# A change to a kernel

A Trainium2 kernel in Tile. Each change is traced through the code before it is run; then its result is given, and at the end why.

## The inputs

From the reference program:

~~~python
D_MODEL = 1024
BATCH = 1
SEQ = 256
DEPTH = 2
CHUNK = 64
PLE_DIM = 256
N_BRANCH = 4
LN_EPS = 1e-5
DEEPNORM_ALPHA = (2 * DEPTH) ** 0.25
DEEPNORM_BETA = (8 * DEPTH) ** -0.25
SB_HEADS = 4
SB_HEAD_DIM = 64
SB_BLOCK = 128
SB_W = SB_HEADS * SB_HEAD_DIM
SG_GROUPS = 4
SG_GROUP_DIM = 64
SG_CHUNK = 128
SG_W = SG_GROUPS * SG_GROUP_DIM
CA_HEADS = 4
CA_HEAD_DIM = 64
CA_LEFT_CHUNKS = 8
CA_BAND = (CA_LEFT_CHUNKS + 1) * CHUNK
CA_REL_MAX = 256
CA_REL_SIZE = (CHUNK - 1) + CA_REL_MAX + 1
CA_W = CA_HEADS * CA_HEAD_DIM
SSD_HEADS = 8
SSD_HEAD_DIM = 64
SSD_GROUPS = 2
SSD_HPG = SSD_HEADS // SSD_GROUPS
SSD_STATE = 64
SSD_CONV = 4
SSD_CHUNK = CHUNK
SSD_INNER = SSD_HEADS * SSD_HEAD_DIM
SSD_CONV_DIM = SSD_INNER + 2 * SSD_GROUPS * SSD_STATE
D_FF = 2816
N_EXPERTS = 8
TOP_K = 2
D_FF_EXPERT = 3584
N_DENSE = (DEPTH + 1) // 2
N_MOE = DEPTH // 2
COLS_A = 3 * SB_W
COLS_B = 2 * SG_W
COLS_C = 3 * CA_W
COLS_D = SSD_INNER + SSD_CONV_DIM + SSD_HEADS
~~~

The reference program's inputs, by name, type and shape:

~~~text
x: float32 [1, 256, 1024]
p: float32 [2, 1, 256, 256]
w_in: float32 [2, 1024, 7432]
w_br_a: float32 [2, 256, 1024]
w_br_b: float32 [2, 256, 1024]
w_br_c: float32 [2, 256, 1024]
w_br_d: float32 [2, 512, 1024]
w_out: float32 [2, 1024, 1024]
sg_ln_g: float32 [2, 256]
sg_ln_b: float32 [2, 256]
sg_w: float32 [2, 4, 128, 128]
sg_b: float32 [2, 4, 128]
ca_rel_bias: float32 [2, 4, 320]
ssd_conv_w: float32 [2, 4, 768]
ssd_conv_b: float32 [2, 768]
ssd_dt_bias: float32 [2, 8]
ssd_a_log: float32 [2, 8]
ssd_d: float32 [2, 8]
ssd_norm_g: float32 [2, 512]
ln1_g: float32 [2, 1024]
ln1_b: float32 [2, 1024]
ffn_w_gate: float32 [1, 1024, 2816]
ffn_w_up: float32 [1, 1024, 2816]
ffn_w_down: float32 [1, 2816, 1024]
moe_router: float32 [1, 1024, 8]
moe_w_gate: float32 [1, 8, 1024, 3584]
moe_w_up: float32 [1, 8, 1024, 3584]
moe_w_down: float32 [1, 8, 3584, 1024]
ple_w_gate: float32 [2, 1024, 1024]
ple_w_proj: float32 [2, 256, 1024]
ln2_g: float32 [2, 1024]
ln2_b: float32 [2, 1024]
~~~

## The kernel

This version passes the check below. Parts that the changes do not touch are left out, as marked.

~~~python
import math
from contextlib import ExitStack
import concourse.bass as bass
import concourse.tile as tile
from concourse import mybir
from concourse._compat import with_exitstack
from concourse.masks import make_identity
F32 = mybir.dt.float32
F32R = mybir.dt.float32r
I32 = mybir.dt.int32
AF = mybir.ActivationFunctionType
ALU = mybir.AluOpType
AX = mybir.AxisListType
PSUM = bass.MemoryType.PSUM
P = 128
D = 1024
KD = D // P
DEPTH = 2
SEQ = 256
TT = SEQ // P
HD = 64
FF = 2816
NE = 8
FE = 3584
FC = 512
NCH = FE // FC
ALPHA = (2 * DEPTH) ** 0.25
EPS = 1e-5
GC = math.sqrt(2.0 / math.pi)
GA = 0.044715
NEG = -1e30
SET_ACT = "silu_and_others"
SET_EXP = "natural_log_exp_and_others"
C_CW, C_CB, C_DS, C_NG, C_DB, C_AL, NPRM = 0, 24, 30, 34, 38, 46, 54
UN = 1024
UW = 1056
RAW, RHI, RLO = 5, 5, 4
WU = 2048
WRAW, WLATE, WHI, WLO = 6, 1, 3, 3
SK, TAIL = 4, 7
D_SILU, D_MULT, D_TURN = 2, 2, 2
LEAD = NE - 1
BIG = 5
HS = P // 2
ALONE = 9
class Pair:
    def __init__(self, hi, lo):
        self.hi, self.lo = hi, lo
    def __getitem__(self, idx):
        return Pair(self.hi[idx], self.lo[idx])
    def view(self, pattern, **kw):
        return Pair(self.hi.rearrange(pattern, **kw), self.lo.rearrange(pattern, **kw))
class ActTables:
    def __init__(self, tc):
        self.tc, self.nc = tc, tc.nc
        self.pre, self.cur = None, []
    def _after(self, inst, name):
        self.tc.add_manual_dep(
            inst,
            name,
            mybir.DependencyInfo(mybir.DependencyClass.NoSync, mybir.DependencyReason.DATA),
            reason="activation table order",
        )
    def use(self, set_name):
        pre = self.nc.scalar.preload_act_table_set(set_name).ins
        for i in self.cur:
            self._after(pre, i.name)
        if self.pre is not None:
            self._after(pre, self.pre.name)
        self.pre, self.cur = pre, []
    def __call__(self, out, in_, func, **kw):
        inst = self.nc.scalar.activation(out, in_, func, **kw)
        i = inst.ins
        self._after(i, self.pre.name)
        self.cur.append(i)
        return inst
@with_exitstack
def trunk_kernel(ctx: ExitStack, tc: tile.TileContext, a: dict, out: bass.AP):
    nc = tc.nc
    act = ActTables(tc)
    mm = nc.tensor.matmul
    const = ctx.enter_context(tc.tile_pool(name="const", bufs=1))
    ringctx, psumctx = ctx.enter_context(ExitStack()), ctx.enter_context(ExitStack())
    ring = ringctx.enter_context(tc.tile_pool(name="ring", bufs=1, side="right", reuse_waits="tile"))
    base = ctx.enter_context(tc.tile_pool(name="base", bufs=2))
    psum = [psumctx.enter_context(tc.tile_pool(name="psum", bufs=1, space=PSUM))]
    few, many = [3], [5]
    def pst(name):
        return psum[0].tile([P, 512], F32, tag="stream", name=name, bufs=few[0])
    def psa(name, tag="acc"):
        return psum[0].tile([P, 512], F32, tag=tag, name=name, bufs=many[0])
    def other_banks():
        psumctx.close()
        psum[0] = psumctx.enter_context(tc.tile_pool(name="psume", bufs=1, space=PSUM, reuse_waits="tile"))
        few[0], many[0] = 4, 2
    def split(src, hi, lo):
        i = nc.scalar.copy(hi, src)
        return i, nc.vector.tensor_tensor(lo, src, hi.bitcast(F32), op=ALU.subtract)
    ahead = []
    wide_ring = []
    count = [0]
    def raw_unit():
        if not wide_ring:
            return ring.tile([P, UW], F32, tag="raw", name="raw", bufs=RAW)
        i = count[0] % (WRAW + WLATE)
        count[0] += 1
        return wide_ring[i >= WRAW].tile([P, WU], F32, tag="wraw", name="wraw", bufs=(WRAW, WLATE)[i >= WRAW])
    def begin_load(src):
        raw = raw_unit()
        nc.sync.dma_start(raw[:, : src.shape[-1]], src)
        ahead.append((src, raw))
    def load(src, n=UN, keep=None, into=None):
        if ahead and ahead[0][0] is src:
            raw = ahead.pop(0)[1]
        else:
            raw = raw_unit()
            nc.sync.dma_start(raw[:, :n], src)
        if into is not None:
            hi, lo = into
        elif wide_ring:
            hi = wide_ring[1].tile([P, WU], F32R, tag="hi", name="whi", bufs=WHI)
            lo = wide_ring[1].tile([P, WU], F32R, tag="lo", name="wlo", bufs=WLO)
        elif keep is None:
            hi = ring.tile([P, UW], F32R, tag="hi", name="hi", bufs=RHI)
            lo = ring.tile([P, UW], F32R, tag="lo", name="lo", bufs=RLO)
        else:
            hi = keep.tile([P, UN], F32R, tag="khi", name="khi", bufs=SK)
            lo = keep.tile([P, UN], F32R, tag="klo", name="klo", bufs=SK)
        last[:] = split(raw[:, :n], hi[:, :n], lo[:, :n])
        if held:
            i = held.pop(0)
            if i:
                order(i, last[1])
        for d in list(delayed):
            d.tick()
        return Pair(hi[:, :n], lo[:, :n])
    delayed, last = [], []
    held = []
    def order(first, then):
        tc.add_manual_dep(
            then.ins,
            first.ins.name,
            mybir.DependencyInfo(mybir.DependencyClass.NoSync, mybir.DependencyReason.DATA),
            reason="order on an engine",
        )
    def after(inst, which):
        order(last[which], inst)
    class Delayed:
        def __init__(self, n, work):
            self.n, self.work = n, work
            delayed.append(self)
            if n == 0:
                self()
        def tick(self):
            self.n -= 1
            if self.n == 0:
                self()
        def __call__(self):
            if self in delayed:
                delayed.remove(self)
                self.work()
    def wmm(*items):
        for o, w, x, first, _ in items:
            mm(o, w.hi, x.hi, start=first, stop=False, skip_group_check=True)
            mm(o, w.hi, x.lo, start=False, stop=False, skip_group_check=True)
        for o, w, x, _, last in items:
            mm(o, w.lo, x.hi, start=False, stop=last, skip_group_check=True)
    def tmm(*items):
        for o, w, x, first, _ in items:
            mm(o, x.hi, w.hi, start=first, stop=False, skip_group_check=True)
        for o, w, x, _, _ in items:
            mm(o, x.lo, w.hi, start=False, stop=False, skip_group_check=True)
        for o, w, x, _, last in items:
            mm(o, x.hi, w.lo, start=False, stop=last, skip_group_check=True)
    def m1(o, l, r, first=True, last=True):
        mm(o, l, r, start=first, stop=last, skip_group_check=True)
    xT = Pair(
        base.tile([P, KD, SEQ], F32R, tag="xhi", name="xhi"),
        base.tile([P, KD, SEQ], F32R, tag="xlo", name="xlo"),
    )
    def load_xT(k0, n):
        raw = ring.tile([P, UW], F32, tag="raw", name="raw", bufs=RAW)
        nc.sync.dma_start(raw[:, : n * SEQ], a["xT"][:, k0 : k0 + n, :])
        r = raw[:, : n * SEQ].rearrange("p (k t) -> p k t", k=n)
        split(r, xT.hi[:, k0 : k0 + n, :], xT.lo[:, k0 : k0 + n, :])
    load_xT(0, 2)
    ident = const.tile([P, P], F32, name="ident")
    make_identity(nc, ident)
    tris = const.tile([P, P], F32, name="tris")
    nc.gpsimd.memset(tris, 1.0)
    one = const.tile([P, P], F32, name="one")
    nc.gpsimd.memset(one, 1.0)
    epst = const.tile([P, 1], F32, name="epst")
    nc.gpsimd.memset(epst, EPS)
    half = const.tile([P, 1], F32, name="half")
    nc.gpsimd.memset(half, -0.5)
    def sel(t, base_, cm, step, fill):
        nc.gpsimd.affine_select(
            t, t, pattern=[[step, P]], base=base_, channel_multiplier=cm, compare_op=ALU.is_ge, fill=fill
        )
    sel(tris, -1, -1, 1, 0.0)
    ident2 = const.tile([P, HS], F32, name="ident2")
    nc.vector.tensor_tensor(ident2, ident[:, 0:HS], ident[:, HS:P], op=ALU.add)
    iota = const.tile([P, P], F32, name="iota")
    nc.gpsimd.iota(iota, pattern=[[1, P]], base=0, channel_multiplier=0, allow_small_or_imprecise_dtypes=True)
    act.use(SET_ACT)
    x = const.tile([P, TT, D], F32, name="x")
    def rsqrt_small(v, n, eps, pool):
        ve = pool.tile([P, n], F32, tag="rs0", name="rs0", bufs=2)
        r = pool.tile([P, n], F32, tag="rs1", name="rs1", bufs=2)
        q = pool.tile([P, n], F32, tag="rs2", name="rs2", bufs=2)
        g = nc.gpsimd
        g.tensor_scalar(ve, v, eps, None, op0=ALU.add)
        g.tensor_tensor(r, ve, half.to_broadcast([P, n]) if n > 1 else half, op=ALU.pow)
        g.tensor_tensor(q, r, r, op=ALU.mult)
        g.tensor_tensor(q, q, ve, op=ALU.mult)
        g.tensor_scalar(q, q, -0.5, 1.5, op0=ALU.mult, op1=ALU.add)
        g.tensor_tensor(r, r, q, op=ALU.mult)
        return r
    def moments(res, pool):
        st = pool.tile([P, 2, 6], F32, tag="lnst", name="lnst", bufs=2)
        for h in range(2):
            nc.vector.bn_stats(st[:, h, :], res[:, h * 512 : (h + 1) * 512])
        mv = pool.tile([P, 2], F32, tag="lnmv", name="lnmv", bufs=2)
        i = nc.vector.bn_aggr(mv, st)
        return mv[:, 0:1], rsqrt_small(mv[:, 1:2], 1, EPS, pool), i
    def layer_norm(res, dst, rows, pool, mom=None, behind=None, to=None):
        mu, r, _ = mom or moments(res, pool)
        for h in range(2):
            s = slice(h * 512, (h + 1) * 512)
            i = nc.vector.scalar_tensor_tensor(
                dst[:, s], res[:, s], mu, rows[:, 0, s], op0=ALU.subtract, op1=ALU.mult
# ... lines 233 to 240 left out
    def layer_norm_split(res, rows, t, dst, pool):
        layer_norm(res, res, rows, pool)
        for h in range(2):
            ps = psa("xtp")
            for j in range(4):
                k = h * 4 + j
                nc.tensor.transpose(ps[:, j * P : (j + 1) * P], res[:, k * P : (k + 1) * P], ident)
            o = (slice(None), slice(h * 4, h * 4 + 4), slice(t * P, (t + 1) * P))
            split(ps.rearrange("p (k t) -> p k t", k=4), dst.hi[o], dst.lo[o])
    class Mixers:
        def __init__(self, l, wk, mix):
            self.l, self.wk, self.mix = l, wk, mix
            t = lambda shape, name: wk.tile(shape, F32, name=name, tag=name)
# ... lines 254 to 259 left out
            s0 = base.tile([P, 2, UN], F32, tag="xhi", name="s0")
            s1 = base.tile([P, 2, UN], F32, tag="xlo", name="s1")
# ... lines 262 to 270 left out
            self.y = Pair(
                mix.tile([P, 10, SEQ], F32R, name="yhi", tag="yhi"),
                mix.tile([P, 10, SEQ], F32R, name="ylo", tag="ylo"),
            )
        def masks(self):
            t = lambda shape, name, dt=F32: self.wk.tile(shape, dt, name=name, tag=name)
# ... lines 277 to 294 left out
            self.identr = t([P, P], "identr", F32R)
            nc.scalar.copy(self.identr, ident)
        def load_prm(self):
            nc.sync.dma_start(self.prm, a["prm"][self.l])
        def col(self, c):
            return self.prm[:, c : c + 1]
        def feat(self, unit, o, xT):
            w = load(a["w_feat"][self.l, unit]).view("p (k c) -> p k c", k=KD)
            wmm(*[(o, w[:, k, :], xT[:, k, :], k == 0, k == KD - 1) for k in range(KD)])
        def tok(self, items, first=None):
            xT = self.xT
            parts = []
            for n, (src, cols, outs) in enumerate(items):
                k = 0
                while k < KD:
                    m = 2 if first and n == 0 and k < 8 else 4
                    c = k % 4 * cols
                    parts.append((outs, k, m, src[k // 4][:, c : c + m * cols]))
                    k += m
            def use(t, w, outs, k0, m):
                o, f = outs[t]
                x = xT[:, k0 : k0 + m, t * P : (t + 1) * P]
                tmm(*[(o, w[:, i, :], x[:, i, :], k0 + i == 0 and f, k0 + i == KD - 1) for i in range(m)])
# ... lines 318 to 362 left out
        def pair_out(self, unit, dst, scale):
            ps = pst("pqk")
            for i in range(2):
                self.feat(unit + i, ps[:, i * SEQ : (i + 1) * SEQ], self.xT)
            nc.scalar.activation(dst.rearrange("p a b -> p (a b)"), ps, AF.Identity, scale=scale)
        def conv(self, i, ps):
            c = self.wk.tile([P, SEQ], F32, tag="cv", name="cv", bufs=2)
            nc.scalar.activation(
                c, ps[:, :SEQ], AF.Identity, bias=self.col(C_CB + i), scale=self.col(C_CW + 18 + i)
            )
            for j in range(3):
                s = 3 - j
                nc.vector.scalar_tensor_tensor(
                    c[:, s:], ps[:, : SEQ - s], self.col(C_CW + 6 * j + i), c[:, s:], op0=ALU.mult, op1=ALU.add
                )
            act(self.xbc[:, i, :], c, AF.Silu)
        def gelu2(self, ps, dst):
            s = self.wk.tile([P, 512], F32, tag="w512", name="w512", bufs=2)
            nc.scalar.activation(s, ps, AF.Square, scale=math.sqrt(GA))
            nc.vector.scalar_tensor_tensor(s, s, 1.0, ps, op0=ALU.add, op1=ALU.mult)
            act(s, s, AF.Tanh, scale=GC)
            nc.vector.scalar_tensor_tensor(dst, s, 1.0, ps, op0=ALU.add, op1=ALU.mult)
        def ssd_dt(self):
# ... lines 386 to 388 left out
            w = lambda name: wk.tile([P, n], F32, tag=name, name=name)
# ... lines 390 to 402 left out
            ea = wk.tile([P, 8], F32, tag="ea", name="ea")
            act(ea, self.prm[:, C_AL : C_AL + 8], AF.Exp)
            self.da = wk.tile([P, TT, 8], F32, tag="da", name="da")
# ... lines 406 to 412 left out
            self.acs = wk.tile([P, 24], F32, tag="acs", name="acs")
            nc.vector.tensor_copy(self.acs, ps[:, :24])
            self.off = wk.tile([P, 8], F32, tag="off", name="off")
# ... lines 416 to 428 left out
            st = self.mix.tile([P, 4, SEQ], F32, tag="t", name="st", bufs=5).rearrange("p a b -> p (a b)")
            self.st = [st[:, 0:384], st[:, 512:896]]
            self.sqs = self.mix.tile([P, 4, SEQ], F32, tag="t", name="sq", bufs=5)
# ... lines 432 to 439 left out
        def ssd_pair(self, i):
# ... lines 441 to 452 left out
            for j in range(2):
                h = 2 * i + j
                e = wk.tile([P, 384], F32, tag="e", name="e", bufs=4)
# ... lines 456 to 477 left out
        def ssd_finish(self):
            wk = self.wk
            r = wk.tile([P, 512], F32, tag="w512", name="w512", bufs=2)
            w = wk.tile([P, 512], F32, tag="w512", name="w512", bufs=2)
# ... lines 482 to 499 left out
        def stick(self, i):
            wk = self.wk
            yp = psa("pya")
            for j in range(2):
# ... lines 504 to 510 left out
                s = wk.tile([P, 384], F32, tag="sp", name="sp", bufs=3)
# ... lines 512 to 518 left out
                e = wk.tile([P, 384], F32, tag="e", name="e", bufs=4)
# ... lines 520 to 524 left out
        def gating(self):
# ... lines 526 to 529 left out
            sgb = wk.tile([P, 2, P], F32, tag="sgb", name="sgb")
# ... lines 531 to 534 left out
            mv = wk.tile([P, TT, 2], F32, tag="sgmv", name="sgmv")
            for t in range(TT):
                st = wk.tile([P, 6], F32, tag="sgst", name="sgst")
# ... lines 538 to 548 left out
            for i in range(2):
# ... lines 550 to 556 left out
                mx = wk.tile([P, SEQ], F32, tag="cv", name="mxd", bufs=2)
# ... lines 558 to 565 left out
        def band(self, i):
# ... lines 567 to 571 left out
            for j in range(2):
# ... lines 573 to 577 left out
                s = wk.tile([P, 384], F32, tag="sp", name="sc", bufs=3)
                m = wk.tile([P, 6], F32, tag="scm", name="scm", bufs=3)
# ... lines 580 to 596 left out
                pt = wk.tile([P, 384], F32, tag="e", name="e", bufs=4)
# ... lines 598 to 602 left out
    def gates(mx, f, xT, mix):
        t = mix.tile([P, 4, SEQ], F32, tag="t", name="t", bufs=5)
# ... lines 605 to 616 left out
        def __init__(self, src):
            self.src, self.u, self.w = src, -1, None
        def get(self, i):
            if i // 8 != self.u:
                self.u = i // 8
                self.w = load(self.src[self.u])
            return self.w[:, (i % 8) * P : (i % 8 + 1) * P]
    def branches(mx, br, f, t, mg, mix):
        ps = [pst("pbr0"), pst("pbr1")]
# ... lines 626 to 644 left out
    def wide(acc, xs, w, t, first, last):
        tmm(*[(acc[t][h], w[:, h * 512 : (h + 1) * 512], xs, first, last) for h in range(2)])
    def accs(name):
        return [[psa(f"{name}{t}{h}") for h in range(2)] for t in range(TT)]
    def dense_ffn(l, x, xT, fp):
# ... lines 650 to 652 left out
        def down(f):
            wd[f] = load(a["ffn_down"][f], keep=fp if f >= nf - SK else None)
            if f < nf - TAIL:
                for t in range(TT):
                    wide(dacc, hs[f][:, t * P : (t + 1) * P], wd[f], t, f == 0, False)
        for f in range(nf):
# ... lines 659 to 664 left out
            g = fp.tile([P, SEQ], F32, tag="g", name="g", bufs=2)
            act(g, ps[0], AF.Silu)
            nc.vector.tensor_tensor(g, g, ps[1], op=ALU.mult)
            hs[f] = Pair(
                fp.tile([P, SEQ], F32R, tag="hhi", name="hhi", bufs=TAIL + 1),
                fp.tile([P, SEQ], F32R, tag="hlo", name="hlo", bufs=TAIL + 1),
# ... lines 671 to 681 left out
    class Route:
        def __init__(self, l, xT, fp):
            t = lambda name, shape=(P, TT, NE): fp.tile(list(shape), F32, name=name, tag=name)
            tmp = fp.tile([P, 4, TT, NE, NE], F32, tag="oh", name="tmp", bufs=3)
            gt, eq = tmp[:, 0], tmp[:, 1]
            wr = fp.tile([P, 2, KD, NE], F32R, tag="ohT", name="wr")
# ... lines 688 to 704 left out
            lT = fp.tile([NE, SEQ], F32, name="lT", tag="oh", bufs=3)
# ... lines 706 to 733 left out
            nc.gpsimd.tensor_copy(self.lower, lower)
        def fold(self, v):
            for n in (4, 2, 1):
                nc.gpsimd.tensor_tensor(v[..., 0:n], v[..., 0:n], v[..., n : 2 * n], op=ALU.add)
            return v[..., 0]
        def order(self):
            t = lambda name, shape: self.fp.tile(list(shape), F32, name=name, tag=name)
# ... lines 741 to 745 left out
            tmp = self.fp.tile([P, 4, NE, NE], F32, name="otmp", tag="oh", bufs=3)
# ... lines 747 to 751 left out
            g.tensor_tensor(gt, gt, eq, op=ALU.add)
            pos = self.fold(gt)
            self.at = t("rat", sq)
            places = iota[:, 0:NE]
# ... lines 756 to 758 left out
            self.cap = t("rcap", (P, NE))
            nc.vector.tensor_scalar(self.cap, pos, BIG - 0.5, float(P - HS), op0=ALU.is_lt, op1=ALU.mult)
            g.tensor_scalar(self.cap, self.cap, float(HS), None, op0=ALU.add)
            ids = tmp[:, 2]
            g.tensor_tensor(ids, self.at, places.unsqueeze(1).to_broadcast(sq), op=ALU.mult)
            self.ids = self.fp.tile([P, NE], I32, name="rids", tag="rids")
            nc.vector.tensor_copy(self.ids, self.fold(ids))
            self.rank_at, self.sel_at = self.by_place(self.rank, "rkat"), self.by_place(self.sel, "rsat")
            over = tmp[:, 3, 0]
# ... lines 768 to 771 left out
            self.cnt = self.fp.tile([P, 1], I32, name="cnt")
            nc.vector.tensor_copy(self.cnt, most)
        def by_place(self, v, name):
            tmp = self.fp.tile([P, TT, NE, NE], F32, name="ptmp", tag="oh", bufs=3)
            four = [P, TT, NE, NE]
            nc.gpsimd.tensor_tensor(
                tmp,
                v.unsqueeze(2).to_broadcast(four),
                self.at.unsqueeze(1).to_broadcast(four),
                op=ALU.mult,
            )
            out = self.fp.tile([P, TT, NE], F32, name=name, tag=name)
            nc.gpsimd.tensor_copy(out, self.fold(tmp))
            return out
        def gates(self):
            lg, fp = self.lg, self.fp
            m = fp.tile([P, TT], F32, name="rm")
            wide_m = m.unsqueeze(2).to_broadcast([P, TT, NE])
            nc.vector.tensor_reduce(m, lg, axis=AX.X, op=ALU.max)
            nc.vector.tensor_tensor(lg, lg, wide_m, op=ALU.subtract)
            act.use(SET_EXP)
            act(lg, lg, AF.Exp)
            act.use(SET_ACT)
            nc.vector.tensor_tensor(lg, lg, self.sel, op=ALU.mult)
            nc.vector.tensor_reduce(m, lg, axis=AX.X, op=ALU.add)
# ... lines 797 to 799 left out
    def onehot(dst, rank, sel_, slots=iota):
        return nc.vector.tensor_scalar(dst, slots, rank, sel_, op0=ALU.is_equal, op1=ALU.mult)
    def gather(oh, xt, n, dst):
        per = 512 // n
        per = 1 << (per.bit_length() - 1)
        for i, part in enumerate((xt.hi, xt.lo)):
            for k0 in range(0, KD, per):
                ps = pst("pga")
                for j in range(per):
                    k = k0 + j
                    for t in range(TT):
                        m1(
                            ps[:, j * n : (j + 1) * n],
                            part[:, t, k * P : (k + 1) * P],
# ... lines 814 to 819 left out
                if len(d.shape) == 4:
                    p3 = p3.rearrange("p k (e n) -> p k e n", e=d.shape[2])
                nc.scalar.copy(d, p3)
                yield
    def gathered(pair):
        return lambda i, a, b: (pair.hi, pair.lo)[i][:, a:b, :]
    class Weights:
        def __init__(self, e):
            g, u, d = (a["moe_" + n] for n in ("gate", "up", "down"))
            if isinstance(e, int):
                g, u, d = g[e], u[e], d[e]
            else:
                g, u, d = (v[bass.ds(e, 1)].squeeze(0) for v in (g, u, d))
            self.proj = [[[m[c, i] for i in range(2)] for c in range(NCH)] for m in (g, u)]
            self.down = [d[k] for k in range(FE // P // 2)]
        def first(self, n):
            g, u = self.proj
            return (g[0] + u[0] + g[1] + u[1] + self.down[0:2])[:n]
    class Expert:
        def __init__(self, w, xg, fp, ep, tick):
            self.w, self.xg, self.fp, self.ep, self.tick = w, xg, fp, ep, tick
            self.h, self.mult, self.hT = {}, {}, None
            self.acc = None
        def proj(self, c, which):
            ps = pst("pe" + "gu"[which])
            for u in range(2):
                w = load(self.w.proj[which][c][u], WU).view("p (k c) -> p k c", k=4)
                ks = range(4 * u, 4 * u + 4)
                tmm(*[(ps, w[:, k % 4, :], self.xg[:, k, :], k == 0, k == KD - 1) for k in ks])
                self.tick()
            if which == 0:
                def silu():
                    self.h[c] = self.fp.tile([P, FC], F32, tag="g", name="eh")
                    after(act(self.h[c], ps, AF.Silu), 0)
                self.silu = Delayed(D_SILU, silu)
            else:
                self.silu()
                h = self.h[c]
                self.mult[c] = Delayed(D_MULT, lambda: after(nc.vector.tensor_tensor(h, h, ps, op=ALU.mult), 1))
        def turn(self, c):
            self.mult.pop(c)()
            h, ps = self.h.pop(c), pst("pht")
            for j in range(FC // P):
                nc.tensor.transpose(ps[:, j * P : (j + 1) * P], h[:, j * P : (j + 1) * P], ident)
            et = self.ep.tile([P, 2, FC], F32R, tag="et", name="et", bufs=2)
            self.hT = Pair(et[:, 0, :], et[:, 1, :])
            hT = self.hT
            def turned():
                i, j = split(ps, hT.hi, hT.lo)
                after(i, 0)
                after(j, 1)
            self.turned = Delayed(D_TURN, turned)
        def down(self, c):
            self.turned()
            if c == 0:
                self.acc = [psa("pey0", "accb"), psa("pey1", "accb")]
            for u in range(2):
                w, items = load(self.w.down[2 * c + u], WU), []
                for i in range(2):
                    j = 2 * u + i
                    x = self.hT[:, j * P : (j + 1) * P]
                    ends = c + j == 0, c == NCH - 1 and j == 3
                    for h in range(2):
                        s = i * D + h * 512
                        items.append((self.acc[h], w[:, s : s + 512], x, *ends))
                tmm(*items)
                self.tick()
        def choice(self, rank, sel_, oh=None):
            if oh is None:
                oh = self.fp.tile([P, TT, P], F32, tag="oh", name="ohs", bufs=3)
                for t in range(TT):
                    onehot(oh[:, t, :], rank[:, t : t + 1], sel_[:, t : t + 1])
            return oh
        def turn_choice(self, choice, dt):
            oh = choice()
            yield
            ps = pst("poht")
            for t in range(TT):
                nc.tensor.transpose(ps[:, t * P : (t + 1) * P], oh[:, t, :].bitcast(F32), ident)
            self.ohT = self.fp.tile([P, SEQ], dt, tag="ohT", name="ohT")
            nc.scalar.copy(self.ohT, ps[:, :SEQ])
            yield
        def combine(self, choice, gate, x, last):
            dt = F32R if last is None else F32
            y = [base.tile([P, D], dt, tag="pp", name="ey", bufs=2) for _ in range(2 if last is None else 1)]
            for h in range(2):
                s = slice(h * 512, (h + 1) * 512)
                if last is None:
                    split(self.acc[h], y[0][:, s], y[1][:, s])
                elif h == 0:
                    nc.scalar.copy(y[0][:, s], self.acc[h])
                else:
                    nc.vector.tensor_copy(y[0][:, s], self.acc[h])
                yield
# ... lines 914 to 916 left out
            for t in range(TT):
                for h in range(2):
                    s = slice(h * 512, (h + 1) * 512)
                    ps = pst("pcb")
                    for i, v in enumerate(y):
                        m1(ps, ohT[:, t * P : (t + 1) * P], v[:, s], i == 0, i == len(y) - 1)
                    nc.vector.scalar_tensor_tensor(
                        x[:, t, s], ps, gate[:, t : t + 1], x[:, t, s], op0=ALU.mult, op1=ALU.add
                    )
                    if last is not None and h:
                        last.append(moments(x[:, t, :], self.fp))
                    yield
    class Small(Expert):
        def passes(self, items):
            for o, w, x, first, _ in items:
                mm(o, x, w.hi, start=first, stop=False, skip_group_check=True)
            for o, w, x, _, last in items:
                mm(o[0:HS, :], x[:, 0:HS], w.lo, start=False, stop=last, skip_group_check=True)
        def proj(self, c, which):
            ps = pst("ps" + "gu"[which])
            for u in range(2):
                w = load(self.w.proj[which][c][u], WU).view("p (k c) -> p k c", k=4)
                ks = range(4 * u, 4 * u + 4)
                self.passes([(ps, w[:, k % 4, :], self.xg[:, k, :], k == 0, k == KD - 1) for k in ks])
                self.tick()
            if which == 0:
                g = self.fp.tile([P, FC], F32, tag="sg", name="sg")
                t = self.fp.tile([HS, FC], F32, tag="st", name="st")
                self.h[c] = g
                def silu():
                    for h in (slice(HS, P), slice(0, HS)):
                        after(act(g[h, :], t, AF.Silu), 0)
                bring = Delayed(D_MULT, lambda: after(nc.scalar.copy(t, ps[HS:P, :]), 0))
                add = Delayed(
                    D_MULT + 1, lambda: after(nc.vector.tensor_tensor(t, ps[0:HS, :], t, op=ALU.add), 1)
                )
                silu = Delayed(D_SILU + 2, silu)
                self.silu = lambda: (bring(), add(), silu())
            else:
                self.silu()
                g = self.h[c]
                self.mult[c] = Delayed(
                    D_MULT, lambda: after(nc.vector.tensor_tensor(g, g, ps, op=ALU.mult), 1)
                )
        def turn(self, c):
            self.mult.pop(c)()
            h, ps = self.h.pop(c), pst("phs")
            n = FC // P
            for j in range(n):
                m1(ps[:, j * HS : (j + 1) * HS], h[:, j * P : (j + 1) * P], ident2)
            et = self.fp.tile([P, n, 2, HS], F32R, tag="es", name="es")
            self.hT = et.rearrange("p j i s -> p j (i s)")
            p3 = ps[:, : n * HS].rearrange("p (j s) -> p j s", j=n)
            def turned():
                i, j = split(p3, et[:, :, 0, :], et[:, :, 1, :])
                after(i, 0)
                after(j, 1)
            self.turned = Delayed(D_TURN + 1, turned)
        def down(self, c):
            self.turned()
            if c == 0:
                self.acc = [psa("pes0", "accs"), psa("pes1", "accs")]
            for u in range(2):
                w, items = load(self.w.down[2 * c + u], WU), []
                for i in range(2):
                    j = 2 * u + i
                    ends = c + j == 0, c == NCH - 1 and j == 3
                    for h in range(2):
                        s = i * D + h * 512
                        items.append((self.acc[h], w[:, s : s + 512], self.hT[:, j, :], *ends))
                self.passes(items)
                self.tick()
        def choice(self, rank, sel_, oh=None):
            oh = self.fp.tile([P, TT, 2, HS], F32, tag="oh", name="ohs", bufs=3)
            slots = iota[:, 0:HS].unsqueeze(1).to_broadcast([P, 2, HS])
            for t in range(TT):
                onehot(oh[:, t], rank[:, t : t + 1], sel_[:, t : t + 1], slots)
            return oh.rearrange("p t i s -> p t (i s)")
    def moe(l, x, xt, fp, ep, route, lead, placed, first, second):
        xgs, chosen, final = {}, {}, []
        def xpair():
            return Pair(
                base.tile([P, KD, SEQ], F32R, tag="xhi", name="xghi"),
                base.tile([P, KD, SEQ], F32R, tag="xlo", name="xglo"),
            )
        def prepare_lead():
            oh = fp.tile([P, TT, P], F32R, tag="oh", name="oh", bufs=3)
            for t in range(TT):
                i = onehot(oh[:, t, :], route.rank[:, t, LEAD : LEAD + 1], route.sel[:, t, LEAD : LEAD + 1])
            placed[:] = [i]
            yield
            chosen[0] = oh
            xg = xpair()
            xgs[0] = xg = xg[:, :, 0:P]
            yield from gather(oh, xt, P, gathered(xg))
        def prepare_pair(p):
            oh = fp.tile([P, TT, 2, P], F32R, tag="oh", name="oh", bufs=3)
            for t in range(TT):
                for j in range(2):
                    q = p + j
                    onehot(oh[:, t, j, :], route.rank_at[:, t, q : q + 1], route.sel_at[:, t, q : q + 1])
                yield
            xg = xpair()
            for j in range(2):
                chosen[p + j], xgs[p + j] = oh[:, :, j, :], xg[:, :, j * P : (j + 1) * P]
            yield from gather(oh.rearrange("p t j s -> p t (j s)"), xt, 2 * P, gathered(xg))
        def prepare_small():
            n = NE - BIG
            oh = fp.tile([P, TT, n, HS], F32R, tag="oh", name="oh", bufs=3)
            for t in range(TT):
                for j in range(n):
                    q = BIG + j
                    onehot(
                        oh[:, t, j, :],
                        route.rank_at[:, t, q : q + 1],
                        route.sel_at[:, t, q : q + 1],
                        iota[:, 0:HS],
                    )
                yield
            xs = fp.tile([P, KD, n, 2, HS], F32R, tag="xs", name="xs")
            for j in range(n):
                xgs[BIG + j] = xs[:, :, j].rearrange("p k i s -> p k (i s)")
            yield from gather(
                oh.rearrange("p t j s -> p t (j s)"), xt, n * HS, lambda i, a, b: xs[:, a:b, :, i, :]
            )
        tasks = []
        def tick(everything=False):
            while tasks:
                if next(tasks[0], tasks) is tasks:
                    tasks.pop(0)
                elif not everything:
                    break
# ... lines 1049 to 1060 left out
        def run(places):
            steps = [(p, c) for p in places for c in range(NCH)]
            ex = {}
            def expert(p):
                if p not in ex:
                    w = lead if p == 0 else Weights(ids[p])
                    ex[p] = (Expert if p < BIG else Small)(w, xgs[p], fp, ep, tick)
                return ex[p]
            for which in range(2):
                expert(places[0]).proj(0, which)
                yield
            for n, (p, c) in enumerate(steps):
# ... lines 1073 to 1077 left out
                if (p, c) == (1, 1):
                    tasks.append(prepare_pair(3))
                nxt = steps[n + 1] if n + 1 < len(steps) else None
                if nxt:
                    expert(nxt[0]).proj(nxt[1], 0)
# ... lines 1083 to 1115 left out
    def moe_rest(l, x, xt, fp, ep, route):
        for t in range(TT):
            nc.vector.tensor_tensor(route.rank[:, t, :], route.rank[:, t, :], route.cap, op=ALU.subtract)
        with tc.For_i(0, NE, 1) as e:
            oh = fp.tile([P, TT, P], F32R, tag="oh", name="oh2", bufs=3)
            for t in range(TT):
                onehot(oh[:, t, :], route.rank[:, t, 0:1], route.sel[:, t, 0:1])
            xg = Pair(
                base.tile([P, KD, P], F32R, tag="xhi", name="xghi"),
                base.tile([P, KD, P], F32R, tag="xlo", name="xglo"),
# ... lines 1126 to 1134 left out
            for v in (route.rank, route.sel, route.gate):
                s = fp.tile([P, TT, NE - 1], F32, tag="lg", name="sh")
                nc.vector.tensor_copy(s, v[:, :, 1:NE])
                nc.vector.tensor_copy(v[:, :, 0 : NE - 1], s)
    for l in range(DEPTH):
        mixctx = ExitStack()
        mix = mixctx.enter_context(tc.tile_pool(name=f"mix{l}", bufs=1, reuse_waits="tile"))
        with tc.tile_pool(name=f"wk{l}", bufs=1, reuse_waits="tile") as wk:
            mx = Mixers(l, wk, mix)
            rest = [2, 4, 6] if l == 0 else []
            def hook(k):
                while rest and rest[0] <= k + 4:
                    load_xT(rest.pop(0), 2)
                    if not rest:
                        mx.load_prm()
            mx.project_tok(xT, hook)
            mx.project_feat()
            act.use(SET_EXP)
            mx.ssd_dt()
            mx.pair_out(12, mx.qa, 0.125)
# ... lines 1155 to 1163 left out
            mx.gating()
            act.use(SET_ACT)
            if l == 0:
                nc.sync.dma_start(x, a["x"].rearrange("(a p) d -> p a d", p=P))
# ... lines 1168 to 1170 left out
            mg = Pair(
                base.tile([P, KD, SEQ], F32R, tag="xhi", name="mhi"),
                base.tile([P, KD, SEQ], F32R, tag="xlo", name="mlo"),
# ... lines 1174 to 1176 left out
            def proj_out(k):
                wo[k] = load(a["w_out"][l, k])
                if k < KD - SK:
                    for t in range(TT):
                        wide(acc, mg[:, k, t * P : (t + 1) * P], wo[k], t, k == 0, False)
# ... lines 1182 to 1194 left out
        with (
            tc.tile_pool(name=f"ff{l}", bufs=1, reuse_waits="tile") as fp,
            tc.tile_pool(name=f"et{l}", bufs=1, side="right", reuse_waits="tile") as ep,
            ExitStack() as widectx,
        ):
            src_p = a["pT"][l].rearrange("p k t -> p (k t)")
            if l % 2:
                wide_ring[:] = [
                    widectx.enter_context(tc.tile_pool(name=n, bufs=1, side=s, reuse_waits="tile"))
                    for n, s in (("wraw", "left"), ("wring", "right"))
                ]
                two = lambda n, *tags: [fp.tile([P, n], F32R, tag=g, name="k" + g, bufs=b) for g, b in tags]
                pT = load(src_p, 2 * SEQ, into=two(2 * SEQ, ("oh", 3), ("oh", 3)))
                pws = load(a["ple_proj"][l], WU, into=two(WU, ("xtlo", 1), ("xs", 1)))
                pws = [pws[:, k * D : (k + 1) * D] for k in range(2)]
            else:
                pT = load(src_p, 2 * SEQ)
                pws = [load(a["ple_proj"][l][:, k * D : (k + 1) * D]) for k in range(2)]
            pT = pT.view("p (k t) -> p k t", k=2)
            pp = [
                base.tile([P, TT, 512], F32, tag="pp", name="pp", bufs=2),
                base.tile([P, TT, 512], F32, tag="pp", name="pp1", bufs=2),
# ... lines 1217 to 1223 left out
            def norm_rows(n, pool, tag):
                r = pool.tile([P, 2, D], F32, tag=tag, name="lng")
                nc.sync.dma_start(r, a["lnp"][l, n : n + 2].rearrange("n p d -> p n d"))
                return r
            lng = norm_rows(0, fp, "rows")
            xT = Pair(
                base.tile([P, KD, SEQ], F32R, tag="xhi", name="xhi"),
                base.tile([P, KD, SEQ], F32R, tag="xlo", name="xlo"),
# ... lines 1232 to 1237 left out
            def gated(h, fresh, apart, behind=None):
                us, os = [], [pst("pgt0"), pst("pgt1")]
                per = 4 if wide_ring else 2
                n = KD // per
                def unit(t, u):
                    x, ks = xT[:, :, t * P : (t + 1) * P], range(per * u, per * u + per)
                    tmm(*[(os[t], us[u][:, k % per, :], x[:, k, :], k == 0, k == KD - 1) for k in ks])
                for u in range(n):
                    c = u * per * 512
                    src = a["ple_gate"][l, h, c // WU][:, c % WU : c % WU + per * 512]
                    us.append(load(src, per * 512).view("p (k c) -> p k c", k=per))
                    for t in range(1 if apart else TT):
                        unit(t, u)
                yield
                if apart:
                    for u in range(n):
                        unit(1, u)
                for t in range(TT):
                    g = fp.tile([P, 512], F32, tag="g", name="pg", bufs=2 - l % 2)
                    act(g, os[t], AF.Tanh, scale=0.5)
                    p = pp[h][:, t, :]
                    xs = x[:, t, h * 512 : (h + 1) * 512]
                    i = nc.vector.scalar_tensor_tensor(p, g, 1.0, p, op0=ALU.add, op1=ALU.mult)
                    if behind:
                        order(behind[0], i)
                    nc.vector.scalar_tensor_tensor(
                        xs, xs, ALPHA if fresh else 1.0, p, op0=ALU.mult, op1=ALU.add
                    )
            if l % 2 == 0:
# ... lines 1267 to 1270 left out
            if l % 2:
# ... lines 1272 to 1278 left out
                xt = Pair(
                    fp.tile([P, TT, D], F32R, tag="rows", name="xthi"), fp.tile([P, TT, D], F32R, name="xtlo")
                )
                for t in range(TT):
                    nc.scalar.copy(xt.hi[:, t, :], x[:, t, :])
                    nc.gpsimd.tensor_tensor(
                        xt.lo[:, t, :], x[:, t, :], xt.hi[:, t, :].bitcast(F32), op=ALU.subtract
                    )
            if l % 2 == 0:
                list(first)
                list(gated(1, True, True))
                dense_ffn(l, x, xT, fp)
            else:
                final = moe(l, x, xt, fp, ep, route, lead, placed, first, gated(1, True, False))
                lng = norm_rows(2, base, "xhi")
            if l + 1 < DEPTH:
                xT = Pair(
                    base.tile([P, KD, SEQ], F32R, tag="xhi", name="xhi"),
                    base.tile([P, KD, SEQ], F32R, tag="xlo", name="xlo"),
                )
            def finish(mom=None):
                if l + 1 < DEPTH:
                    for t in range(TT):
                        layer_norm_split(x[:, t, :], lng, t, xT, fp)
                    return
                mom = mom or [moments(x[:, t, :], fp) for t in range(TT)]
                for t in range(TT):
                    xo = base.tile([P, D], F32, tag="pp", name="xo", bufs=2)
                    layer_norm(x[:, t, :], xo, lng, fp, mom[t], None, out[t * P : (t + 1) * P, :])
# ... lines 1308 to 1310 left out
            elif l % 2:
                cnt = nc.values_load(route.cnt[0:1, 0:1], min_val=0, max_val=2 * SEQ)
                with tc.If(cnt > SEQ):
                    moe_rest(l, x, xt, fp, ep, route)
                    finish()
def lay_out(np, i):
    f = {k: np.asarray(v) for k, v in i.items()}
    c = np.ascontiguousarray
    L = DEPTH
# ... lines 1320 to 1324 left out
    def units(m, cols):
        t = m.reshape(*m.shape[:-2], KD, P, m.shape[-1])
        return np.stack(
            [t[..., s : s + P].swapaxes(-3, -2).reshape(*m.shape[:-2], P, KD * P) for s in cols], axis=-3
        )
# ... lines 1330 to 1337 left out
    def halves(m):
        n = m.shape[-1]
        return c(m.reshape(L, 2, 4, P, n).transpose(0, 1, 3, 2, 4).reshape(L, 2, P, 4 * n))
# ... lines 1341 to 1346 left out
    a["w_out"] = c(f["w_out"].reshape(L, KD, P, D))
    pg = f["ple_w_gate"].reshape(L, 2, 4, P, 2, 512).transpose(0, 4, 1, 3, 2, 5)
    a["ple_gate"] = c(pg).reshape(L, 2, 2, P, WU)
    a["ple_proj"] = c(f["ple_w_proj"].reshape(L, 2, P, D).transpose(0, 2, 1, 3)).reshape(L, P, 2 * D)
    ffc = [P * t for t in range(FF // P)]
# ... lines 1352 to 1355 left out
    for n, k in (("moe_gate", "moe_w_gate"), ("moe_up", "moe_w_up")):
        m = f[k][0].reshape(NE, 2, 4, P, NCH, FC).transpose(0, 4, 1, 3, 2, 5)
        a[n] = c(m).reshape(NE, NCH, 2, P, WU)
    m = f["moe_w_down"][0].reshape(NE, FE // P // 2, 2, P, D).transpose(0, 1, 3, 2, 4)
    a["moe_down"] = c(m).reshape(NE, FE // P // 2, P, WU)
    def tiles(v):
        return v.reshape(L, -1, P).transpose(0, 2, 1)
# ... lines 1363 to 1385 left out
def kernel(**inputs):
# ... lines 1387 to 1391 left out
    aps = {
        n: nc.dram_tensor(f"in_{n}", v.shape, mybir.dt.from_np(v.dtype), kind="ExternalInput").ap()
        for n, v in arrays.items()
    }
    out = nc.dram_tensor("out_0_dram", (SEQ, D), F32, kind="ExternalOutput").ap()
# ... lines 1397 to 1401 left out
~~~

## The check

Each version is built for the chip and then run in the instruction-level simulator with its race detector on. The run must end, and the outputs must be finite and agree with the reference within bounds. A version can fail by a data race, a semaphore race, a deadlock, NaN or inf, wrong values, a read of memory that it has not written, or a refusal by the build. The simulator fills memory that was never written with NaN and refuses most reads of bytes that still belong to an earlier tile. Tile gives a tile its slot at its first write; tiles of one tag take their slots in the order in which the code first writes them, while other ready work may be reordered; a deadlock over slots is found when the kernel is built.

## Change 1, to the kernel above

~~~diff
--- before.py
+++ after.py
@@ -201,6 +201,8 @@
     sel(tris, -1, -1, 1, 0.0)
     ident2 = const.tile([P, HS], F32, name="ident2")
     nc.vector.tensor_tensor(ident2, ident[:, 0:HS], ident[:, HS:P], op=ALU.add)
+    ident2r = const.tile([P, HS], F32R, name="ident2r")
+    nc.scalar.copy(ident2r, ident2)
     iota = const.tile([P, P], F32, name="iota")
     nc.gpsimd.iota(iota, pattern=[[1, P]], base=0, channel_multiplier=0, allow_small_or_imprecise_dtypes=True)
     act.use(SET_ACT)
@@ -938,26 +940,28 @@
                 w = load(self.w.proj[which][c][u], WU).view("p (k c) -> p k c", k=4)
                 ks = range(4 * u, 4 * u + 4)
                 self.passes([(ps, w[:, k % 4, :], self.xg[:, k, :], k == 0, k == KD - 1) for k in ks])
+                if which == 1 and u == 0:
+                    self.fold()
                 self.tick()
             if which == 0:
                 g = self.fp.tile([P, FC], F32, tag="sg", name="sg")
-                t = self.fp.tile([HS, FC], F32, tag="st", name="st")
+                t = self.fp.tile([HS, FC], F32R, tag="st", name="st")
                 self.h[c] = g
+                bring = Delayed(D_MULT, lambda: after(nc.scalar.copy(t, ps[HS:P, :]), 0))
+                def fold():
+                    bring()
+                    m1(ps[0:HS, :], ident2r[0:HS, :], t, False, True)
+                    self.silu = Delayed(D_SILU, silu)
                 def silu():
-                    for h in (slice(HS, P), slice(0, HS)):
-                        after(act(g[h, :], t, AF.Silu), 0)
-                bring = Delayed(D_MULT, lambda: after(nc.scalar.copy(t, ps[HS:P, :]), 0))
-                add = Delayed(
-                    D_MULT + 1, lambda: after(nc.vector.tensor_tensor(t, ps[0:HS, :], t, op=ALU.add), 1)
+                    for h in (slice(0, HS), slice(HS, P)):
+                        after(act(g[h, :], ps[0:HS, :], AF.Silu), 0)
+                self.fold = fold
+            else:
+                g, silu = self.h[c], self.silu
+                mult = Delayed(
+                    D_MULT + 1, lambda: (silu(), after(nc.vector.tensor_tensor(g, g, ps, op=ALU.mult), 1))
                 )
-                silu = Delayed(D_SILU + 2, silu)
-                self.silu = lambda: (bring(), add(), silu())
-            else:
-                self.silu()
-                g = self.h[c]
-                self.mult[c] = Delayed(
-                    D_MULT, lambda: after(nc.vector.tensor_tensor(g, g, ps, op=ALU.mult), 1)
-                )
+                self.mult[c] = lambda: (silu(), mult())
         def turn(self, c):
             self.mult.pop(c)()
             h, ps = self.h.pop(c), pst("phs")
~~~

### Trace

1. The diff, hunk by hunk.
 - Constants: a new tile `ident2r`, [128, 64] F32R in `const`, written by `nc.scalar.copy(ident2r, ident2)`.
 - `Small.proj`, unit loop: after the passes of `which == 1`, `u == 0`, `self.fold()` is called before `self.tick()`.
 - `which == 0`: `t` (tag "st", [64, 512]) becomes F32R. The VectorE `add` goes. `fold` forces `bring`, runs a matmul into `ps[0:HS, :]` with start False, and registers `silu` with delay 2. `silu` now reads PSUM `ps[0:HS, :]` and writes g[0:64], then g[64:128].
 - `which == 1`: `mult` is delayed 3 and calls `silu()` first; `self.mult[c]` becomes a lambda forcing both.

2. `ident2r`: who writes the bytes before the read? `ident2` is `ident[:, 0:HS] + ident[:, HS:P]` on VectorE, written just above; the ScalarE copy reads it and Tile carries the dependency. Row p of 0..63 holds 1 in column p from the first half and 0 from the second, so `ident2r[0:HS, :]` is the 64×64 identity. Ones and zeros survive an F32R copy exactly. The copy precedes `act.use(SET_ACT)`, but so does the `nc.scalar.copy` inside `load_xT(0, 2)`; the Trainium skill lists copy among the functions present in every set. Growth is 64 × 4 = 256 bytes per partition; the total cannot be formed, since many tiles are left out.

3. What does `ps` hold when `fold` runs? In `passes`, `mm(o, x, w.hi, ...)` has a 128-column stationary: rows 0..63 get hi·hi and rows 64..127 get lo·hi. The second loop adds hi·lo to rows 0..63. After u=0 (k 0..3, start at k=0) and u=1 (k 4..7), the sum still to form is rows 0..63 plus rows 64..127. `bring` copies rows 64..127 to `t` on partitions 0..63. The matmul `m1(ps[0:HS, :], ident2r[0:HS, :], t, False, True)` has K=64, M=64, N=512, and adds identity.T @ t onto rows 0..63: the same sum that `add` formed.

4. Does start False really add there? The Trainium skill says that a matmul without `first_mm` adds where the written bit is set. The k=0 pass cleared the bank's bits over four quadrants and set all 512 columns; no other group uses that bank while this tile holds it. The bits for rows 0..63 are set, so it accumulates. The earlier `stop` has no effect on hardware, and `m1` passes `skip_group_check=True`.

5. Are the operands legal? Stationary and moving are both F32R, both start at partition 0, both are written as F32R by ScalarE. The output is one bank: 512 × 4 = 2048 bytes. The row tile is 64 rows, against 128 in neighbouring passes. Could two row tiles write one bank together? The passes around `fold` write the up-projection's own tile, a different bank. The earlier writers of `ps` finished before `bring` read it, and the matmul waits for `t`. The next writer of that bank is a later tile, after `silu` releases it. No overlap is left.

6. Precision: `t` is rounded to F32R. It holds the lo·hi correction only, already small against hi·hi, so the rounding is of second order. The down side rounds nothing new.

7. Does `silu` read complete data? `fold` emits the matmul, then registers `silu`, so its two ACTIVATEs come later in the code and depend on PSUM rows 0..63. Reading partitions 0..63 and writing 64..127 shifts by whole quadrants, as `bring` does the other way. The old `silu` wrote the same two halves from a 64-row source. Both halves of `g` are written before `mult` reads `g`.

8. Names and closures. `silu` is local in both branches, but each `proj` call has its own frame: `fold` closes over the frame of `which == 0`, where `def silu` has run by then. In `which == 1`, `self.silu` was set by `fold` at u=0, before the else branch reads it, so no older object is picked up. `mult` is bound before its lambda can run, the delay being 3 and not 0.

9. Delays by hand, first trip: `proj(0, 0)` ends and `bring` has n=2. If `proj(0, 1)` follows, its load u=0 makes n=1; `fold` then forces `bring`, which is ordered after the split by `last[0]`. `silu` has n=2; load u=1 makes 1; the next load makes 0 and runs it. `mult` has n=3, registered after u=1; it runs three loads later or when `turn(c)` pops it. In `turn`, `(silu(), mult())` runs before `pst("phs")` and before g is transposed. If no further load came, `turn` would force both. A second call finds the object absent from `delayed` and does nothing.

10. Single-slot tags. "st": trip n's `bring` comes after trip n−1's `fold` matmul, the last reader of the old `t`, both in code order. "sg": the first write of g is `silu`, now later than before, so the old g's readers in the previous `turn` are no nearer to it. Neither creates a wait on a later instruction.

11. PSUM slots: does holding `ps` longer deadlock the four "stream" banks? Suppose the middle trip goes `proj(n,0)`, `turn(n-1)`, `proj(n,1)`, `down(n-1)`. Live are gate, "phs", up, and one task tile from `tick`, whose copy comes before its yield in `gather`, `turn_choice` and `combine`: four. The first load of `down` runs `silu` and frees the gate tile. The up tile's `mult` runs at the third load, before the next gate tile's first matmul. The count stays at four, and every holder's last reader precedes the write that needs the slot. The exact order in `run` is left out, so this is the count the printed lines support. Banks: 4 + 2 + 2 = 8.

12. Cycle between engines? The matmul on TensorE waits for `bring` on ScalarE; `bring` waits for the gate passes and the split that `last[0]` orders it after. That split needs older ring slots, freed by matmuls ahead of the new one. All edges, the NoSync ones included, point backwards in code. The removed `add` took its waits with it; the matmul's data dependencies replace them.

13. Weighing: no fault was found. The riskiest new access is the accumulating matmul into `ps[0:HS, :]`, closed by the bits set in `passes` and by its dependency on `t`. What remains open is slot pressure in the unseen part of `run` and 256 bytes of SBUF. The forecast is that it passes.

Verdict before the run: it passes the check (chance of passing: 82 in 100).

### Result

The version deadlocked.

~~~text
DeadlockException: Deadlock detected!
Tile ohs_11283 (needed by I-11284, InstTensorScalarPtr from kernel.py::803) is waiting for a slot of tag 'oh' of pool 'ff1' (bufs=3); all of that tag's slots are held by oh_10130, oh_8288, oh_9289.
Tile pg_9262 (needed by I-9263, InstActivation from kernel.py::72) is waiting for a slot of tag 'g' of pool 'ff1' (bufs=1); all of that tag's slots are held by eh_9073.
Tile phs_9312 (needed by I-9313, InstMatmult from kernel.py::176) is waiting for a slot of tag 'stream' of pool 'psume' (bufs=4); all of that tag's slots are held by peg_9270, pgt0_9199, pgt1_9200, psg_9168.
Tile sg_9197 (needed by I-9379, InstActivation from kernel.py::72) is waiting for a slot of tag 'sg' (without tag= or offset=, a tile's tag is its name) of pool 'ff1' (bufs=1); all of that tag's slots are held by sg_9011.
Tile whi_9401 (needed by I-9403, InstTensorCopy from kernel.py::97) is waiting for a slot of tag 'hi' of pool 'wring' (bufs=3); all of that tag's slots are held by whi_9321, whi_9344, whi_9373.
Tile wraw_9555 (needed by I-9556, InstDMACopy from kernel.py::117) is waiting for a slot of tag 'wraw' (without tag= or offset=, a tile's tag is its name) of pool 'wraw' (bufs=6); all of that tag's slots are held by wraw_9399, wraw_9425, wraw_9450, wraw_9497, wraw_9518, wraw_9536.
Tile wraw_9612 (needed by I-9613, InstDMACopy from kernel.py::117) is waiting for a slot of tag 'wraw' (without tag= or offset=, a tile's tag is its name) of pool 'wring' (bufs=1); all of that tag's slots are held by wraw_9477.
If the tiles on a line above must be live at the same time, raise bufs= for their tag or give some of them another tag.
  line 1401, in kernel: with tile.TileContext(nc) as tc:
~~~

## Trying a fix

phs_9312 needs a "stream" bank; psg_9168, peg_9270, pgt0_9199 and pgt1_9200 hold all four. The change made `silu` the gate bank's last reader: it writes sg_9197 at I-9379. Tag "sg" has one slot, held by sg_9011, which likely waits for the transposing matmuls of `turn` into phs_9312. That closes a cycle. The removed `add` emptied the gate bank into "st" without needing `g`. The gated tiles wait through pg_9262 for eh_9073, so they cannot give way. The repair must let `silu` write while the old `g` lives. `t` dies at the `fold` matmul, exactly before `silu`: with both under "sg" and two slots, `g` inherits `t`'s 2048 bytes. A second "sg" beside "st" would add 2048 bytes per partition.

~~~diff
--- before.py
+++ after.py
@@ -945,6 +945,6 @@
                 self.tick()
             if which == 0:
-                g = self.fp.tile([P, FC], F32, tag="sg", name="sg")
-                t = self.fp.tile([HS, FC], F32R, tag="st", name="st")
+                g = self.fp.tile([P, FC], F32, tag="sg", name="sg", bufs=2)
+                t = self.fp.tile([HS, FC], F32R, tag="sg", name="st", bufs=2)
                 self.h[c] = g
                 bring = Delayed(D_MULT, lambda: after(nc.scalar.copy(t, ps[HS:P, :]), 0))
~~~

First writes alternate `t`, `g`, `t`, `g`. With the old `g` in one slot, `t` takes the other, `fold` frees it, and `silu` takes it, so the gate bank empties before phs_9312. Space is unchanged: two slots of 2048 bytes replace "sg" and "st". The next `t` needs the older `g` gone, which its `turn` has done. The remaining risk is a second cycle over banks or the three "hi" slots, since `mult` waits one load longer. Chance of passing: 77 in 100.

The patched version passed the check.

The patched version passed; it was not run on a chip. The patch cures the fault for the check and keeps `fold` and Silu from PSUM. `bring` gives up its own "st" slot and now shares "sg" with `g`. "The repair must let `silu` write while the old `g` lives" is too strong: draining the bank into another free tile would also do. "which its `turn` has done" rests on left-out lines of `run`. The message puts the Silu at I-9379 after I-9313 in the code, so the cure also rests on Tile running that Silu ahead of the matmul that waits for a bank; the check allows such reordering of ready work.

## Why change 1 failed

The rule is that a bank is free only once its last reader has run, and a reader that writes a new tile cannot run before that tile has a slot. The check states that a slot is given at the first write; that it is freed after the last reader fits the holders in the message. Before the change, Silu read only `t`, so a wait for `g` did not keep the gate bank. The big expert's gate bank could not help either: its Silu writes tag `g` behind the Tanh of `gated`, since I-9263 comes before peg_9270 and first writes of one tag keep their code order. That Tanh waits for eh_9073, whose last readers in the code are the transposes of the big expert's `turn` into another "stream" bank.

On a chip. The build stops while the instructions are being ordered, so no program exists and nothing reaches a chip.

The trace in hindsight. Step 11 failed. It allowed "one task tile from `tick`", from `gather`, `turn_choice` and `combine`, and missed `gated`, which is passed to `moe` and takes two banks in `[pst("pgt0"), pst("pgt1")]`, freed by a Tanh into tag `g`. It counted one gate tile, where the message shows two held at once. Its claim that "every holder's last reader precedes the write that needs the slot" is false: the Silu at I-9379 comes after I-9313.

Step 10 said of "st" and "sg" that "Neither creates a wait on a later instruction". For each tag alone that holds, since I-9379 waits for the readers of sg_9011 from I-9313 on, which come earlier in the code. The step never asked what Silu holds while it waits. Step 7 had already shown Silu reading PSUM, so the bank and the single `sg` slot were linked.

Step 12's "All edges ... point backwards in code" is false for slots: I-9313 waits for a bank whose release comes later in the code.

The link was in print: the pool of `sg` has `bufs=1`, the change removes `add`, and `turn` reads the old `g` into a new `pst` tile. The patched version breaks it by giving `g` the slot that `t` leaves. Which tiles hold the banks together comes from the message, since part of `run` is left out.

To carry over. When a change moves the last read of a tile to an instruction that first writes a tile of another tag, follow the slots of that tag to their own last readers, and ask whether one of them needs, directly or through further tiles, a slot of the first tile's tag. Count every tile that interleaved code holds at that point, such as the two of `gated`.
